# Normalised gated linear attention plus sink sliding-window attention block, float32

A Trainium2 kernel in Tile, and a series of changes to it. Each change is traced through the code, then its result is given.

Every large product goes through `gemm`, which loads weight chunks of up to KW = 2 row tiles by 512 columns into `raw`, splits them into `hi` and `lo` on ScalarE and VectorE, and accumulates three float32r matmuls per row tile into each of two PSUM tiles `acc`, one for each 128 tokens. The stationary operand is a transposed, equally split activation (`hT`, `oaT`, `obT` or `mT`), so the rows of `acc` are tokens and its columns are weight columns. `rstd` is computed from `ssq` and applied when the `acc` of an input projection is evacuated, so the input projections run on `x` scaled only by the gain. The linear attention builds its scores chunk by chunk from cumulative decays, the window attention uses an additive `mask` and a sink, and gates merge both into `ya` before the last product, the residual sum in `x2` and the final norm. Tile derives the semaphores and the slot reuse from the tile accesses.

## The reference

~~~python
import jax, jax.numpy as jnp
from jax import lax
import numpy as np
D_MODEL = 4096
BATCH = 1
SEQ = 256
DEPTH = 1
GLA_HEADS = 8
GLA_DK = 128
GLA_DV = 256
GLA_QK_WIDTH = GLA_HEADS * GLA_DK
GLA_V_WIDTH = GLA_HEADS * GLA_DV
GLA_DECAY_RANK = 16
GLA_GATE_NORMALIZER = 16.0
GLA_LOG_DECAY_MIN = -1.0
GLA_CHUNK = 64
SWA_Q_HEADS = 32
SWA_KV_HEADS = 8
SWA_HEAD_DIM = 64
SWA_WINDOW = 128
SWA_Q_WIDTH = SWA_Q_HEADS * SWA_HEAD_DIM
SWA_KV_WIDTH = SWA_KV_HEADS * SWA_HEAD_DIM
IN_SPLITS = (GLA_QK_WIDTH, GLA_QK_WIDTH, GLA_V_WIDTH, GLA_V_WIDTH, GLA_DECAY_RANK,
             SWA_Q_WIDTH, SWA_KV_WIDTH, SWA_KV_WIDTH, SWA_Q_WIDTH, D_MODEL, D_MODEL)
IN_WIDTH = sum(IN_SPLITS)
RMS_EPS = 1e-6
kernel_name = "gla_swa_sink_gated_hybrid"
def rms_norm(x, g):
    xf = x.astype(jnp.float32)
    y = xf * lax.rsqrt(jnp.mean(xf * xf, axis=-1, keepdims=True) + RMS_EPS)
    return (y * g.astype(jnp.float32)).astype(x.dtype)
def split_columns(z, sizes):
    out, off = [], 0
    for s in sizes:
        out.append(z[..., off:off + s])
        off += s
    return out
def gla_mix(q, k, v, log_a):
    B_, S_, H, DK = q.shape
    DV = v.shape[-1]
    C = GLA_CHUNK
    N = S_ // C
    def chunk(t):
        return t.astype(jnp.float32).reshape(B_, N, C, H, t.shape[-1]).transpose(0, 3, 1, 2, 4)
    qf = chunk(q) * (DK ** -0.5)
    kf, vf, la = chunk(k), chunk(v), chunk(log_a)
    b = jnp.cumsum(la, axis=3)
    b_ref = b[:, :, :, C // 2:C // 2 + 1]
    b_last = b[:, :, :, C - 1:C]
    A = jnp.einsum('bhnid,bhnjd->bhnij', qf * jnp.exp(b - b_ref), kf * jnp.exp(b_ref - b))
    causal = jnp.tril(jnp.ones((C, C), dtype=bool))
    A = jnp.where(causal, A, 0.0)
    o_intra = jnp.einsum('bhnij,bhnjv->bhniv', A, vf)
    q_inter = qf * jnp.exp(b)
    k_state = kf * jnp.exp(b_last - b)
    decay = jnp.exp(b_last[:, :, :, 0, :])
    def step(state, xs):
        qn, kn, vn, dn = xs
        o = jnp.einsum('bhcd,bhdv->bhcv', qn, state)
        state = dn[..., None] * state + jnp.einsum('bhcd,bhcv->bhdv', kn, vn)
        return state, o
    xs = (jnp.moveaxis(q_inter, 2, 0), jnp.moveaxis(k_state, 2, 0),
          jnp.moveaxis(vf, 2, 0), jnp.moveaxis(decay, 2, 0))
    s0 = jnp.zeros((B_, H, DK, DV), jnp.float32)
    _, o_inter = lax.scan(step, s0, xs)
    o = o_intra + jnp.moveaxis(o_inter, 0, 2)
    return o.transpose(0, 2, 3, 1, 4).reshape(B_, S_, H, DV)
def swa_sink_mix(q, k, v, sinks):
    B_, S_, HQ, HD = q.shape
    G = SWA_KV_HEADS
    R = HQ // G
    W = SWA_WINDOW
    N = S_ // W
    qb = q.astype(jnp.float32).reshape(B_, N, W, G, R, HD)
    def band(t):
        tp = jnp.pad(t.astype(jnp.float32), ((0, 0), (W, 0), (0, 0), (0, 0))).reshape(B_, N + 1, W, G, HD)
        return jnp.concatenate([tp[:, :-1], tp[:, 1:]], axis=2)
    kb, vb = band(k), band(v)
    s = jnp.einsum('bnqgrd,bnkgd->bngrqk', qb, kb) * (HD ** -0.5)
    qi = jnp.arange(W)[:, None]
    kj = jnp.arange(2 * W)[None, :]
    local = (kj > qi) & (kj <= qi + W)
    key_pos = jnp.arange(N)[:, None, None] * W + kj[None] - W
    valid = local[None] & (key_pos >= 0)
    s = jnp.where(valid[None, :, None, None], s, jnp.finfo(jnp.float32).min)
    sink = sinks.astype(jnp.float32).reshape(1, 1, G, R, 1, 1)
    m = jnp.maximum(jnp.max(s, axis=-1, keepdims=True), sink)
    p = jnp.exp(s - m)
    probs = p / (jnp.sum(p, axis=-1, keepdims=True) + jnp.exp(sink - m))
    o = jnp.einsum('bngrqk,bnkgd->bnqgrd', probs, vb)
    return o.reshape(B_, S_, HQ * HD)
def setup_inputs(seed: int = 0) -> dict:
    key = jax.random.key(seed)
    ks = jax.random.split(key, 13)
    f32 = jnp.float32
    x = jax.random.normal(ks[0], (BATCH, SEQ, D_MODEL), f32)
    norm_gains = 1.0 + 0.02 * jax.random.normal(ks[1], (DEPTH, D_MODEL), f32)
    w_in = jax.random.normal(ks[2], (DEPTH, D_MODEL, IN_WIDTH), f32) * D_MODEL ** -0.5
    b_gates = 0.1 * jax.random.normal(ks[3], (DEPTH, 2, D_MODEL), f32)
    w_decay_up = jax.random.normal(ks[4], (DEPTH, GLA_DECAY_RANK, GLA_QK_WIDTH), f32) * GLA_DECAY_RANK ** -0.5
    b_decay = 0.1 * jax.random.normal(ks[5], (DEPTH, GLA_QK_WIDTH), f32)
    gla_norm_gains = 1.0 + 0.02 * jax.random.normal(ks[6], (DEPTH, GLA_DV), f32)
    sinks = 0.5 * jax.random.normal(ks[7], (DEPTH, SWA_Q_HEADS), f32)
    w_gla_out = jax.random.normal(ks[8], (DEPTH, GLA_V_WIDTH, D_MODEL), f32) * GLA_V_WIDTH ** -0.5
    w_swa_out = jax.random.normal(ks[9], (DEPTH, SWA_Q_WIDTH, D_MODEL), f32) * SWA_Q_WIDTH ** -0.5
    w_out = jax.random.normal(ks[10], (DEPTH, D_MODEL, D_MODEL), f32) * D_MODEL ** -0.5
    final_norm_gain = 1.0 + 0.02 * jax.random.normal(ks[11], (D_MODEL,), f32)
    return {"x": x, "norm_gains": norm_gains, "w_in": w_in, "b_gates": b_gates,
            "w_decay_up": w_decay_up, "b_decay": b_decay, "gla_norm_gains": gla_norm_gains,
            "sinks": sinks, "w_gla_out": w_gla_out, "w_swa_out": w_swa_out,
            "w_out": w_out, "final_norm_gain": final_norm_gain}
def reference(x, norm_gains, w_in, b_gates, w_decay_up, b_decay, gla_norm_gains,
              sinks, w_gla_out, w_swa_out, w_out, final_norm_gain):
    B_, S_, _ = x.shape
    for l in range(DEPTH):
        h = rms_norm(x, norm_gains[l])
        z = h @ w_in[l]
        (gq, gk, gv, gg, gdec, sq, sk, sv, sg, ga, gb) = split_columns(z, IN_SPLITS)
        logit = (gdec @ w_decay_up[l] + b_decay[l]).astype(jnp.float32)
        log_a = jnp.maximum(jax.nn.log_sigmoid(logit) / GLA_GATE_NORMALIZER, GLA_LOG_DECAY_MIN)
        o_a = gla_mix(gq.reshape(B_, S_, GLA_HEADS, GLA_DK),
                      gk.reshape(B_, S_, GLA_HEADS, GLA_DK),
                      gv.reshape(B_, S_, GLA_HEADS, GLA_DV),
                      log_a.reshape(B_, S_, GLA_HEADS, GLA_DK))
        o_a = rms_norm(o_a, gla_norm_gains[l]).reshape(B_, S_, GLA_V_WIDTH).astype(x.dtype)
        y_a = (o_a * jax.nn.silu(gg)) @ w_gla_out[l]
        o_b = swa_sink_mix(sq.reshape(B_, S_, SWA_Q_HEADS, SWA_HEAD_DIM),
                           sk.reshape(B_, S_, SWA_KV_HEADS, SWA_HEAD_DIM),
                           sv.reshape(B_, S_, SWA_KV_HEADS, SWA_HEAD_DIM),
                           sinks[l]).astype(x.dtype)
        y_b = (o_b * jax.nn.silu(sg)) @ w_swa_out[l]
        merged = jax.nn.sigmoid(ga + b_gates[l, 0]) * y_a + jax.nn.sigmoid(gb + b_gates[l, 1]) * y_b
        x = x + merged @ w_out[l]
    return rms_norm(x, final_norm_gain)
_drawn_inputs = setup_inputs
def setup_inputs(seed=0):
    import zlib
    import numpy as np
    out = dict(_drawn_inputs(seed))
    spreads = {}
    factors = {'norm_gains': 3.466,
     'b_gates': 4.638,
     'b_decay': 4.143,
     'gla_norm_gains': 23.487,
     'sinks': 49.417,
     'final_norm_gain': 8.249}
    for name, (base, spread) in spreads.items():
        noise = np.random.default_rng([zlib.crc32(name.encode()), seed]).standard_normal(out[name].shape)
        drawn = base * np.exp(spread * noise) if base else spread * noise
        out[name] = __import__('jax').numpy.asarray(drawn.astype(out[name].dtype))
    for name, factor in factors.items():
        out[name] = (out[name] * factor).astype(out[name].dtype)
    return out
~~~

## The kernel

This version passes the check below.

~~~python
from contextlib import ExitStack
import concourse.bass as bass
import concourse.tile as tile
from concourse import mybir
from concourse._compat import with_exitstack
from concourse.masks import make_identity
F32 = mybir.dt.float32
F32R = mybir.dt.float32r
AF = mybir.ActivationFunctionType
ALU = mybir.AluOpType
AX = mybir.AxisListType
P = 128
S = 256
NT = S // P
DM = 4096
NB = 512
KT = DM // P
KW = 2
GH, DK, DV = 8, 128, 256
RANK = 16
CH = 64
HQ, HKV, HD = 32, 8, 64
OKT = 2048 // P
NBLK = DM // NB
EPS = 1e-6
STG = 3
NEG = -3.4028234663852886e38
BLOCKS = []
for _g in range(2):
    BLOCKS += [("gq", _g), ("gk", _g)]
    for _p in range(2):
        BLOCKS += [("gv", 2 * _g + _p), ("gg", 2 * _g + _p)]
BLOCKS += [("sk", 0), ("sv", 0)]
for _i in range(4):
    BLOCKS += [("sq", _i), ("sg", _i)]
for _n in range(NBLK):
    BLOCKS += [("ga", _n), ("gb", _n)]
BLOCK_AT = {b: i for i, b in enumerate(BLOCKS)}
@with_exitstack
def trunk_kernel(
    ctx: ExitStack,
    tc: tile.TileContext,
    xT: bass.AP,
    x: bass.AP,
    win: bass.AP,
    wdec: bass.AP,
    wgla: bass.AP,
    wswa: bass.AP,
    wout: bass.AP,
    gin: bass.AP,
    bgates: bass.AP,
    wup: bass.AP,
    bdec: bass.AP,
    gng: bass.AP,
    sinks: bass.AP,
    gfin: bass.AP,
    out: bass.AP,
):
    nc = tc.nc
    const = ctx.enter_context(tc.tile_pool(name="const", bufs=1))
    big = ctx.enter_context(tc.tile_pool(name="big", bufs=1))
    stage = ctx.enter_context(tc.tile_pool(name="stage", bufs=STG))
    acc_ps = ctx.enter_context(tc.tile_pool(name="acc_ps", bufs=4, space=bass.MemoryType.PSUM))
    ps = ctx.enter_context(tc.tile_pool(name="ps", bufs=4, space=bass.MemoryType.PSUM))
    def pst(name):
        return ps.tile([P, 512], F32, tag="ps", name=name)
    ident = const.tile([P, P], F32, name="ident")
    make_identity(nc, ident)
    gin_sb = const.tile([P, KT], F32, name="gin_sb")
    nc.scalar.dma_start(gin_sb, gin)
    rstd = const.tile([P, NT], F32, name="rstd")
    ones = const.tile([P, 1], F32, name="ones")
    nc.gpsimd.memset(ones, 1.0)
    nc.scalar.copy(rstd, ones.broadcast_to([P, NT]))
    mhalf = const.tile([P, NT * 4], F32, name="mhalf")
    nc.gpsimd.memset(mhalf, -0.5)
    def rms_scale(o, ssum, n):
        nc.vector.tensor_scalar(o, ssum, 1.0 / n, EPS, ALU.mult, ALU.add)
        nc.gpsimd.tensor_tensor(o, o, mhalf[:, : o.shape[1]], ALU.pow)
    hT = big.tile([P, KT, 2, S], F32R, tag="hT", name="hT")
    xsb = big.tile([P, KT, S], F32, tag="oT", name="xsb")
    def first_inputs(gp, ssq):
        def before(k0, n):
            with tc.high_priority(PRIO):
                if k0 < 4 or k0 % 4 == 0:
                    m = n if k0 < 4 else 4
                    nc.sync.dma_start(xsb[:, k0 : k0 + m, :], xT[:, k0 : k0 + m, :])
                for kt in range(k0, k0 + n):
                    g = gin_sb[:, kt : kt + 1]
                    nc.scalar.activation(hT[:, kt, 0, :], xsb[:, kt, :], AF.Copy, scale=g)
                    nc.vector.scalar_tensor_tensor(
                        hT[:, kt, 1, :], xsb[:, kt, :], g, hT[:, kt, 0, :].bitcast(F32), ALU.mult, ALU.subtract
                    )
            xr = xsb[:, k0 : k0 + n, :]
            if k0 < KW:
                nc.scalar.activation(ssq[:, k0 : k0 + n, :], xr, AF.Square)
                return
            sq = gp.tile([P, KW, S], F32, tag="sq", name=f"sq{k0}", bufs=2)
            nc.scalar.activation(sq, xr, AF.Square)
            nc.gpsimd.tensor_tensor(ssq, ssq, sq, ALU.add)
        return before
    PRIO = 400
    WHOLE = [(k, KW) for k in range(0, KT, KW)]
    RAMP = [(k, 1) for k in range(KW)] + WHOLE[1:]
    def gemm(name, lhs, w, nkt, before=None, chunks=WHOLE, trail=0, hold=None):
        acc = [acc_ps.tile([P, NB], F32, tag="acc", name=f"{name}_a{t}") for t in range(NT)]
        def products(t, k0, n, hi, lo):
            ts = slice(t * P, (t + 1) * P)
            for i in range(n):
                kt = k0 + i
                lh, ll = lhs[:, kt, 0, ts], lhs[:, kt, 1, ts]
                nc.tensor.matmul(acc[t], lh, hi[:, i, :], start=kt == 0, stop=False)
                nc.tensor.matmul(acc[t], lh, lo[:, i, :], start=False, stop=False)
                nc.tensor.matmul(acc[t], ll, hi[:, i, :], start=False, stop=kt == nkt - 1)
        chunks = [c for c in chunks if c[0] < nkt]
        held = []
        for ci, (k0, n) in enumerate(chunks):
            left = len(chunks) - ci
            if before is not None:
                before(k0, n)
            with tc.high_priority(PRIO):
                raw = stage.tile([P, n, NB], F32, tag="raw", name=f"{name}_r{k0}", bufs=4)
                nc.sync.dma_start(raw, w[k0 // KW][:, k0 % KW : k0 % KW + n, :])
                if STG < left <= trail:
                    hi, lo = hold[:, trail - left, 0], hold[:, trail - left, 1]
                else:
                    hi = stage.tile([P, n, NB], F32R, tag="hi", name=f"{name}_h{k0}")
                    lo = stage.tile([P, n, NB], F32R, tag="lo", name=f"{name}_l{k0}")
                nc.scalar.copy(hi, raw)
                nc.vector.tensor_tensor(lo, raw, hi.bitcast(F32), ALU.subtract)
            products(0, k0, n, hi, lo)
            if left <= trail:
                held.append((k0, n, hi, lo))
            else:
                products(1, k0, n, hi, lo)
        for h in held:
            products(1, *h)
        return acc
    def zblock(kind, i, **kw):
        return gemm(f"{kind}{i}", hT, win[BLOCK_AT[kind, i]], KT, **kw)
    def rs(t):
        return rstd[:, t : t + 1]
    def split_to(dst, src_ps):
        hi, lo = dst
        nc.scalar.copy(hi, src_ps)
        nc.vector.tensor_tensor(lo, src_ps, hi.bitcast(F32), ALU.subtract)
    def transpose_split(oT, kt0, src, nk, name):
        for k2 in range(0, nk, 2):
            tp = pst(f"{name}_t{k2}")
            for k in range(2):
                for t in range(NT):
                    c = (k2 + k) * P
                    nc.tensor.transpose(
                        tp[:, k * S + t * P : k * S + (t + 1) * P], src[:, t, c : c + P], ident
                    )
            v = tp.rearrange("p (k s) -> p k s", k=2)
            ks = slice(kt0 + k2, kt0 + k2 + 2)
            split_to((oT[:, ks, 0, :], oT[:, ks, 1, :]), v)
    with tc.tile_pool(name="gla", bufs=1) as gp:
        ssq = gp.tile([P, KW, S], F32, name="ssq")
        q0 = zblock("gq", 0, before=first_inputs(gp, ssq), chunks=RAMP)
        k0 = zblock("gk", 0)
        oaT = big.tile([P, OKT, 2, S], F32R, tag="oT", name="oaT")
        xps = pst("xps")
        for t in range(NT):
            for i in range(KW):
                nc.tensor.matmul(
                    xps[:, t : t + 1], ssq[:, i, t * P : (t + 1) * P], ones, start=i == 0, stop=i == KW - 1
                )
        rms_scale(rstd, xps[:, 0:NT], DM)
        wd_raw = stage.tile([P, KT, RANK], F32, tag="raw", name="wd_raw", bufs=4)
        nc.sync.dma_start(wd_raw, wdec)
        wd = gp.tile([P, KT, 2, RANK], F32R, name="wd")
        nc.scalar.copy(wd[:, :, 0, :], wd_raw)
        nc.vector.tensor_tensor(wd[:, :, 1, :], wd_raw, wd[:, :, 0, :].bitcast(F32), ALU.subtract)
        dps = pst("dps")
        for kt in range(KT):
            nc.tensor.matmul(
                dps[0 : 2 * RANK, :], wd[:, kt], hT[:, kt], start=kt == 0, stop=kt == KT - 1
            )
        gd = gp.tile([2 * RANK, S], F32, name="gd")
        nc.scalar.copy(gd, dps[0 : 2 * RANK, 0:S])
        nc.vector.tensor_tensor(gd, gd, dps[0 : 2 * RANK, S : 2 * S], ALU.add)
        rps = pst("rps")
        for t in range(NT):
            rb = gp.tile([P, 2 * RANK], F32, name=f"rb{t}")
            nc.vector.tensor_copy(rb, rs(t).broadcast_to([P, 2 * RANK]))
            nc.tensor.matmul(rps[0 : 2 * RANK, t * P : (t + 1) * P], rb, ident, start=True, stop=True)
        nc.vector.tensor_tensor(gd, gd, rps[0 : 2 * RANK, 0:S], ALU.mult)
        wup_sb = gp.tile([2 * RANK, GH * DK], F32, name="wup_sb")
        nc.scalar.dma_start(wup_sb[0:RANK, :], wup)
        nc.scalar.dma_start(wup_sb[RANK : 2 * RANK, :], wup)
        bdec_sb = gp.tile([P, GH], F32, name="bdec_sb")
        nc.scalar.dma_start(bdec_sb, bdec)
        gng_sb = gp.tile([P, DV], F32, name="gng_sb")
        nc.scalar.dma_start(gng_sb, gng.partition_broadcast(P))
        cmask = gp.tile([P, S], F32, name="cmask")
        nc.gpsimd.memset(cmask, 1.0)
        nc.gpsimd.memset(cmask.rearrange("p (n c) -> p n c", c=CH)[:, :, 0:1], 0.0)
        def headsT(name, acc, scale):
            zt = gp.tile([P, NT, NB], F32, tag="zt", name=f"{name}_z")
            for t in range(NT):
                nc.scalar.activation(zt[:, t, :], acc[t], AF.Copy, scale=rs(t))
            o = gp.tile([P, 4, S], F32, tag=name[:2], name=f"{name}T")
            for j2 in range(2):
                tp = pst(f"{name}_tp{j2}")
                for j in range(2):
                    for t in range(NT):
                        c = (j2 * 2 + j) * P
                        nc.tensor.transpose(
                            tp[:, j * S + t * P : j * S + (t + 1) * P], zt[:, t, c : c + P], ident
                        )
                nc.vector.tensor_scalar(
                    o[:, 2 * j2 : 2 * j2 + 2, :].rearrange("p h s -> p (h s)"), tp, scale, None, ALU.mult
                )
            return o
        def ch(ap):
            return ap.rearrange("p h (n c) -> p (h n) c", c=CH)
        for g in range(2):
            accq = q0 if g == 0 else zblock("gq", g)
            qT = headsT(f"gq{g}", accq, DK**-0.5)
            l = gp.tile([P, 4, S], F32, tag="e0", name=f"l{g}")
            for j2 in range(2):
                lp = pst(f"lp{g}{j2}")
                for j in range(2):
                    h = g * 4 + j2 * 2 + j
                    nc.tensor.matmul(
                        lp[:, j * S : (j + 1) * S], wup_sb[:, h * DK : (h + 1) * DK], gd, start=True, stop=True
                    )
                for j in range(2):
                    h = g * 4 + j2 * 2 + j
                    nc.vector.tensor_scalar(
                        l[:, j2 * 2 + j, :], lp[:, j * S : (j + 1) * S], bdec_sb[:, h : h + 1], None, ALU.add
                    )
            a = gp.tile([P, 4, S], F32, tag="e1", name=f"a{g}")
            nc.vector.scalar_tensor_tensor(a, l, -1.0, l, ALU.mult, ALU.max)
            nc.scalar.activation(a, a, AF.Exp, scale=-1.0)
            nc.scalar.activation(a, a, AF.Ln, bias=1.0)
            nc.vector.scalar_tensor_tensor(l, l, 0.0, a, ALU.min, ALU.subtract)
            nc.vector.tensor_scalar(l, l, 1.0 / 16.0, -1.0, ALU.mult, ALU.max)
            b = gp.tile([P, 4, S], F32, tag="b", name=f"b{g}")
            for j in range(4):
                nc.vector.tensor_tensor_scan(b[:, j, :], cmask, l[:, j, :], 0.0, ALU.mult, ALU.add)
            b3 = ch(b)
            acck = k0 if g == 0 else zblock("gk", g)
            kT = headsT(f"gk{g}", acck, 1.0)
            qs = gp.tile([P, 4, S], F32, tag="qs", name=f"qs{g}")
            ks = gp.tile([P, 4, S], F32, tag="ks", name=f"ks{g}")
            d = gp.tile([P, 4, S], F32, tag="e0", name=f"d{g}")
            e = gp.tile([P, 4, S], F32, tag="e1", name=f"e{g}_0")
            nc.vector.tensor_tensor(
                ch(d), b3, b3[:, :, CH // 2 : CH // 2 + 1].broadcast_to([P, 16, CH]), ALU.subtract
            )
            nc.scalar.activation(e, d, AF.Exp)
            nc.vector.tensor_tensor(qs, qT, e, ALU.mult)
            e = gp.tile([P, 4, S], F32, tag="e1", name=f"e{g}_1")
            nc.scalar.activation(e, d, AF.Exp, scale=-1.0)
            nc.vector.tensor_tensor(ks, kT, e, ALU.mult)
            e = gp.tile([P, 4, S], F32, tag="e1", name=f"e{g}_2")
            nc.scalar.activation(e, b, AF.Exp)
            nc.vector.tensor_tensor(qT, qT, e, ALU.mult)
            dec = gp.tile([P, 4, 4], F32, tag="dec", name=f"dec{g}")
            nc.vector.tensor_copy(
                dec, e.rearrange("p h (n c) -> p h n c", c=CH)[:, :, :, CH - 1]
            )
            d = gp.tile([P, 4, S], F32, tag="e0", name=f"d{g}_1")
            nc.vector.tensor_tensor(
                ch(d), b3[:, :, CH - 1 : CH].broadcast_to([P, 16, CH]), b3, ALU.subtract
            )
            nc.scalar.activation(d, d, AF.Exp)
            nc.vector.tensor_tensor(kT, kT, d, ALU.mult)
            k2 = gp.tile([P, 4, 2 * CH], F32, tag="k2", name=f"k2{g}")
            k3 = gp.tile([P, 4, 2 * CH], F32, tag="k3", name=f"k3{g}")
            nc.vector.tensor_tensor(
                k2[:, :, 0:CH], kT[:, :, 0:CH], dec[:, :, 1:2].broadcast_to([P, 4, CH]), ALU.mult
            )
            nc.vector.tensor_copy(k2[:, :, CH:], kT[:, :, CH : 2 * CH])
            nc.vector.tensor_tensor(k3, k2, dec[:, :, 2:3].broadcast_to([P, 4, 2 * CH]), ALU.mult)
            for p in range(2):
                pi = 2 * g + p
                accv = zblock("gv", pi)
                v = gp.tile([P, NT, 2 * DV], F32, tag="v", name=f"v{pi}")
                for t in range(NT):
                    nc.scalar.activation(v[:, t, :], accv[t], AF.Copy, scale=rs(t))
                accg = None
                oraw = gp.tile([P, 2, NT, DV], F32, tag="oraw", name=f"oraw{pi}")
                ss = gp.tile([P, 2 * NT], F32, tag="ss", name=f"ss{pi}")
                for j in range(2):
                    h = p * 2 + j
                    ap_ = pst(f"at{pi}{j}")
                    def c(n):
                        return slice(n * CH, (n + 1) * CH)
                    def mm(cols, rows, lhsT, rhs):
                        nc.tensor.matmul(ap_[rows, cols], lhsT, rhs, start=True, stop=True)
                    top, bot, al = slice(0, CH), slice(CH, P), slice(0, P)
                    mm(c(0), al, ks[:, h, 0:P], qs[:, h, c(0)])
                    mm(c(1), top, kT[:, h, c(0)], qT[:, h, c(1)])
                    mm(c(1), bot, ks[:, h, c(1)], qs[:, h, c(1)])
                    mm(c(2), al, k2[:, h, :], qT[:, h, c(2)])
                    mm(c(3), al, k3[:, h, :], qT[:, h, c(3)])
                    mm(c(4), al, ks[:, h, P:S], qs[:, h, c(2)])
                    mm(c(5), top, kT[:, h, c(2)], qT[:, h, c(3)])
                    mm(c(5), bot, ks[:, h, c(3)], qs[:, h, c(3)])
                    at = gp.tile([P, 3, P], F32, tag="at", name=f"ats{pi}{j}", bufs=2)
                    nc.vector.tensor_copy(at.rearrange("p a b -> p (a b)"), ap_[:, 0 : 3 * P])
                    for blk in (0, 2):
                        nc.gpsimd.affine_select(
                            out=at[:, blk, :], in_=at[:, blk, :], pattern=[[1, P]],
                            compare_op=ALU.is_ge, fill=0.0, base=0, channel_multiplier=-1,
                        )
                    vh = slice(j * DV, (j + 1) * DV)
                    op = pst(f"op{pi}{j}")
                    nc.tensor.matmul(op[:, 0:DV], at[:, 0, :], v[:, 0, vh], start=True, stop=True)
                    nc.tensor.matmul(op[:, DV:], at[:, 1, :], v[:, 0, vh], start=True, stop=False)
                    nc.tensor.matmul(op[:, DV:], at[:, 2, :], v[:, 1, vh], start=False, stop=True)
                    nc.vector.tensor_copy(oraw[:, j].rearrange("p t d -> p (t d)"), op)
                    for t in range(NT):
                        jk = gp.tile([P, DV], F32, tag="jk", name=f"jk{pi}{j}{t}")
                        nc.scalar.activation(
                            jk, oraw[:, j, t, :], AF.Square, accum_out=ss[:, j * NT + t : j * NT + t + 1]
                        )
                rms_scale(ss, ss, DV)
                accg = zblock("gg", pi)
                gt = gp.tile([P, NT, 2 * DV], F32, tag="gt", name=f"gt{pi}")
                for t in range(NT):
                    nc.scalar.activation(gt[:, t, :], accg[t], AF.Sigmoid, scale=rs(t))
                    nc.vector.scalar_tensor_tensor(gt[:, t, :], accg[t], rs(t), gt[:, t, :], ALU.mult, ALU.mult)
                gt4 = gt.rearrange("p t (h d) -> p t h d", d=DV)
                for j in range(2):
                    for t in range(NT):
                        ov = oraw[:, j, t, :]
                        nc.vector.scalar_tensor_tensor(
                            ov, ov, ss[:, j * NT + t : j * NT + t + 1], gng_sb, ALU.mult, ALU.mult
                        )
                        nc.vector.tensor_tensor(gt4[:, t, j, :], ov, gt4[:, t, j, :], ALU.mult)
                transpose_split(oaT, pi * 4, gt, 4, f"oa{pi}")
    late = ctx.enter_context(tc.tile_pool(name="late", bufs=1))
    ya = late.tile([P, NT, DM], F32, tag="ya", name="ya")
    with tc.tile_pool(name="swa", bufs=1) as sp:
        mask = sp.tile([P, 3, P], F32, name="mask")
        nc.gpsimd.memset(mask, 0.0)
        for blk, op, base, cm, st in ((0, ALU.is_ge, 0, 1, -1), (1, ALU.is_gt, 0, -1, 1), (2, ALU.is_ge, 0, 1, -1)):
            nc.gpsimd.affine_select(
                out=mask[:, blk, :], in_=mask[:, blk, :], pattern=[[st, P]], compare_op=op,
                fill=NEG, base=base, channel_multiplier=cm,
            )
        mask2 = mask.rearrange("p a b -> p (a b)")
        sink_sb = sp.tile([P, HQ], F32, name="sink_sb")
        nc.scalar.dma_start(sink_sb, sinks.partition_broadcast(P))
        def pairsT(name, acc, tag):
            zt = sp.tile([P, NT, NB], F32, tag="zt", name=f"{name}_z")
            for t in range(NT):
                nc.scalar.activation(zt[:, t, :], acc[t], AF.Copy, scale=rs(t))
            o = sp.tile([P, 4, S], F32, tag=tag, name=f"{name}T")
            for j2 in range(2):
                tp = pst(f"{name}_tp{j2}")
                for j in range(2):
                    for t in range(NT):
                        c = (j2 * 2 + j) * P
                        nc.tensor.transpose(
                            tp[:, j * S + t * P : j * S + (t + 1) * P], zt[:, t, c : c + P], ident
                        )
                nc.vector.tensor_copy(o[:, 2 * j2 : 2 * j2 + 2, :].rearrange("p h s -> p (h s)"), tp)
            return o
        kT = pairsT("sk0", zblock("sk", 0), "kT")
        accv = zblock("sv", 0)
        v = sp.tile([P, NT, NB], F32, tag="sv", name="sv")
        for t in range(NT):
            nc.scalar.activation(v[:, t, :], accv[t], AF.Copy, scale=rs(t))
        for n in range(NBLK):
            acc = gemm(f"ya{n}", oaT, wgla[n], OKT)
            for t in range(NT):
                nc.scalar.copy(ya[:, t, n * NB : (n + 1) * NB], acc[t])
        obT = big.tile([P, OKT, 2, S], F32R, tag="oT", name="obT")
        for i in range(4):
            qT = pairsT(f"sq{i}", zblock("sq", i), "qT")
            on = sp.tile([P, NT, NB], F32, tag="on", name=f"on{i}")
            for a in range(2):
                s4 = sp.tile([P, 4, 3 * P], F32, tag="s4", name=f"s4_{i}{a}", bufs=2)
                for jj in range(2):
                    j = a * 2 + jj
                    for half in range(2):
                        hs = slice(half * HD, (half + 1) * HD)
                        sps = pst(f"s{i}{j}{half}")
                        nc.tensor.matmul(sps[:, 0:P], qT[hs, j, 0:P], kT[hs, i, 0:P], start=True, stop=True)
                        nc.tensor.matmul(sps[:, P : 3 * P], qT[hs, j, P:S], kT[hs, i, :], start=True, stop=True)
                        nc.vector.scalar_tensor_tensor(
                            s4[:, jj * 2 + half, :], sps[:, 0 : 3 * P], HD**-0.5, mask2, ALU.mult, ALU.add
                        )
                mx = sp.tile([P, 4, 2], F32, tag="mx", name=f"mx{i}{a}")
                sm = sp.tile([P, 4, 2], F32, tag="sm", name=f"sm{i}{a}")
                es = sp.tile([P, 4, 2], F32, tag="es", name=f"es{i}{a}")
                q0_ = (i * 2 + a) * 4
                sk_b = sink_sb[:, q0_ : q0_ + 4].unsqueeze(2).broadcast_to([P, 4, 2])
                nc.vector.tensor_reduce(mx[:, :, 0], s4[:, :, 0:P], AX.X, ALU.max)
                nc.vector.tensor_reduce(mx[:, :, 1], s4[:, :, P:], AX.X, ALU.max)
                nc.vector.tensor_tensor(mx, mx, sk_b, ALU.max)
                nc.vector.tensor_scalar(mx, mx, -1.0, None, ALU.mult)
                nc.vector.tensor_tensor(es, sk_b, mx, ALU.add)
                for k in range(4):
                    for t, cs in ((0, slice(0, P)), (1, slice(P, 3 * P))):
                        nc.scalar.activation(
                            s4[:, k, cs], s4[:, k, cs], AF.Exp, bias=mx[:, k, t : t + 1],
                            accum_out=sm[:, k, t : t + 1],
                        )
                nc.scalar.activation(es, es, AF.Exp)
                nc.vector.tensor_tensor(sm, sm, es, ALU.add)
                nc.vector.reciprocal(sm, sm)
                ops = pst(f"so{i}{a}")
                op4 = ops.rearrange("p (k t d) -> p k t d", k=4, t=NT)
                for k in range(4):
                    kv = 2 * i + (k % 2)
                    vs = slice(kv * HD, (kv + 1) * HD)
                    tp = pst(f"pt{i}{a}{k}")
                    for m in range(3):
                        nc.tensor.transpose(tp[:, m * P : (m + 1) * P], s4[:, k, m * P : (m + 1) * P], ident)
                    pT = sp.tile([P, 3, P], F32, tag="pT", name=f"pT{i}{a}{k}", bufs=2)
                    if k % 2:
                        nc.vector.tensor_copy(pT.rearrange("p a b -> p (a b)"), tp[:, 0 : 3 * P])
                    else:
                        nc.scalar.copy(pT.rearrange("p a b -> p (a b)"), tp[:, 0 : 3 * P])
                    nc.tensor.matmul(op4[:, k, 0, :], pT[:, 0, :], v[:, 0, vs], start=True, stop=True)
                    nc.tensor.matmul(op4[:, k, 1, :], pT[:, 1, :], v[:, 0, vs], start=True, stop=False)
                    nc.tensor.matmul(op4[:, k, 1, :], pT[:, 2, :], v[:, 1, vs], start=False, stop=True)
                nc.vector.tensor_tensor(
                    on[:, :, a * 256 : (a + 1) * 256].rearrange("p t (k d) -> p k t d", d=HD),
                    op4,
                    sm.unsqueeze(3).broadcast_to([P, 4, NT, HD]),
                    ALU.mult,
                )
            accg = zblock("sg", i)
            for t in range(NT):
                sg = sp.tile([P, NB], F32, tag="sg", name=f"sg{i}{t}")
                nc.scalar.activation(sg, accg[t], AF.Sigmoid, scale=rs(t))
                nc.vector.scalar_tensor_tensor(sg, accg[t], rs(t), sg, ALU.mult, ALU.mult)
                nc.vector.tensor_tensor(on[:, t, :], on[:, t, :], sg, ALU.mult)
            transpose_split(obT, i * 4, on, 4, f"ob{i}")
    def merged(n):
        transpose_split(mT, n * 4, ya[:, :, n * NB : (n + 1) * NB], 4, f"m{n}")
    with tc.tile_pool(name="mrg", bufs=1) as mp:
        for n in range(NBLK):
            cs = slice(n * NB, (n + 1) * NB)
            sig = []
            for w, kind in enumerate(("ga", "gb")):
                bt = mp.tile([P, NB], F32, tag=f"bt{w}", name=f"bt{w}{n}", bufs=2)
                nc.scalar.dma_start(bt, bgates[w, cs].partition_broadcast(P))
                acc = zblock(kind, n)
                sgm = mp.tile([P, NT, NB], F32, tag=f"sgm{w}", name=f"sgm{w}{n}")
                for t in range(NT):
                    nc.vector.scalar_tensor_tensor(sgm[:, t, :], acc[t], rs(t), bt, ALU.mult, ALU.add)
                    nc.scalar.activation(sgm[:, t, :], sgm[:, t, :], AF.Sigmoid)
                sig.append(sgm)
            if n == NBLK - 1:
                mT = big.tile([P, KT, 2, S], F32R, tag="hT", name="mT")
                for m in range(n):
                    merged(m)
            for t in range(NT):
                nc.vector.tensor_tensor(ya[:, t, cs], ya[:, t, cs], sig[0][:, t, :], ALU.mult)
            acc = gemm(f"yb{n}", obT, wswa[n], OKT)
            for t in range(NT):
                nc.vector.tensor_tensor(sig[1][:, t, :], acc[t], sig[1][:, t, :], ALU.mult)
                nc.vector.tensor_tensor(ya[:, t, cs], ya[:, t, cs], sig[1][:, t, :], ALU.add)
    with tc.tile_pool(name="fin", bufs=1) as fp:
        gf = fp.tile([P, DM], F32, name="gf")
        nc.scalar.dma_start(gf, gfin.partition_broadcast(P))
        hold = None
        x2 = big.tile([P, NT, DM], F32, tag="oT", name="x2")
        st = fp.tile([P, NT, NBLK], F32, name="st")
        for n in range(NBLK):
            cs = slice(n * NB, (n + 1) * NB)
            xt = fp.tile([P, NT, NB], F32, tag="xt", name=f"xt{n}", bufs=2)
            nc.scalar.dma_start(xt, x[:, cs].rearrange("(t p) c -> p t c", p=P))
            if n == NBLK - 1:
                hold = late.tile([P, 4, 2, KW, NB], F32R, tag="ya", name="hold")
            acc = gemm(
                f"o{n}", mT, wout[n], KT,
                before=(lambda k0, _: merged(NBLK - 1) if k0 == 8 else None) if n == 0 else None,
                trail=STG + 4 if n == NBLK - 1 else 0, hold=hold,
            )
            for t in range(NT):
                nc.vector.tensor_tensor(x2[:, t, cs], acc[t], xt[:, t, :], ALU.add)
                nc.scalar.activation(xt[:, t, :], x2[:, t, cs], AF.Square, accum_out=st[:, t, n : n + 1])
                if n < NBLK - 1:
                    nc.vector.tensor_tensor(x2[:, t, cs], x2[:, t, cs], gf[:, cs], ALU.mult)
        for t in range(NT):
            sf = fp.tile([P, 1], F32, name=f"sf{t}")
            nc.vector.tensor_reduce(sf, st[:, t, :], AX.X, ALU.add)
            rms_scale(sf, sf, DM)
            at = 0
            for c, w in enumerate((512, 1024, 1024, 1024, 512)):
                os = slice(at, at + w)
                at += w
                if at == DM:
                    nc.vector.scalar_tensor_tensor(x2[:, t, os], x2[:, t, os], sf, gf[:, os], ALU.mult, ALU.mult)
                elif c % 2 == 0:
                    nc.vector.tensor_scalar(x2[:, t, os], x2[:, t, os], sf, None, ALU.mult)
                else:
                    nc.scalar.activation(x2[:, t, os], x2[:, t, os], AF.Copy, scale=sf)
                nc.sync.dma_start(out[t * P : (t + 1) * P, os], x2[:, t, os])
def _tiles(w, nblk):
    import numpy as np
    k = w.shape[0]
    w = w.reshape(k // (KW * P), KW, P, nblk, NB)
    return np.ascontiguousarray(w.transpose(3, 0, 2, 1, 4))
def kernel(**inputs):
    import numpy as np
    import concourse.bacc as bacc
    from concourse.bass_utils import run_bass_kernel_spmd as run
    i = {k: np.asarray(v) for k, v in inputs.items()}
    x = i["x"][0]
    w = i["w_in"][0]
    sizes = [("gq", 1024), ("gk", 1024), ("gv", 2048), ("gg", 2048), ("gd", RANK), ("sq", 2048),
             ("sk", 512), ("sv", 512), ("sg", 2048), ("ga", DM), ("gb", DM)]
    at, off = {}, 0
    for name, n in sizes:
        at[name] = off
        off += n
    heads = np.array([8 * g + 4 * half + j for g in range(4) for j in range(4) for half in range(2)])
    hcols = (heads[:, None] * HD + np.arange(HD)[None]).ravel()
    cols = []
    for kind, n in BLOCKS:
        c = np.arange(n * NB, (n + 1) * NB)
        if kind in ("sq", "sg"):
            c = hcols[c]
        cols.append(at[kind] + c)
    cols = np.concatenate(cols)
    arrays = {
        "xT": np.ascontiguousarray(x.T.reshape(KT, P, S).transpose(1, 0, 2)),
        "x": np.ascontiguousarray(x),
        "win": _tiles(w[:, cols], len(BLOCKS)),
        "wdec": np.ascontiguousarray(
            w[:, at["gd"] : at["gd"] + RANK].reshape(KT, P, RANK).transpose(1, 0, 2)
        ),
        "wgla": _tiles(i["w_gla_out"][0], NBLK),
        "wswa": _tiles(i["w_swa_out"][0][hcols], NBLK),
        "wout": _tiles(i["w_out"][0], NBLK),
        "gin": np.ascontiguousarray(i["norm_gains"][0].reshape(KT, P).T),
        "bgates": np.ascontiguousarray(i["b_gates"][0]),
        "wup": np.ascontiguousarray(i["w_decay_up"][0]),
        "bdec": np.ascontiguousarray(i["b_decay"][0].reshape(GH, DK).T),
        "gng": np.ascontiguousarray(i["gla_norm_gains"][0]),
        "sinks": np.ascontiguousarray(i["sinks"][0][heads]),
        "gfin": np.ascontiguousarray(i["final_norm_gain"]),
    }
    nc = bacc.Bacc("TRN2", target_bir_lowering=False, num_devices=1)
    args = [
        nc.dram_tensor(f"in_{k}_dram", a.shape, mybir.dt.from_np(a.dtype), kind="ExternalInput").ap()
        for k, a in arrays.items()
    ]
    o = nc.dram_tensor("out_0_dram", (S, DM), F32, kind="ExternalOutput").ap()
    with tile.TileContext(nc) as tc:
        trunk_kernel(tc, *args, o)
    r = run(nc, [{f"in_{k}_dram": a for k, a in arrays.items()}], core_ids=[0])
    return r.results[0]["out_0_dram"].reshape(1, S, DM)
~~~

## The check

Each version is built for the chip and then run in the instruction-level simulator with its race detector on. The run must end, and the outputs must be finite and agree with the reference within bounds. A version can fail by a data race (a PSUM bank conflict among them), a semaphore race, a deadlock, NaN or inf, wrong values, a read of memory that it has not written, or a refusal by the build. The simulator fills memory that was never written with NaN and refuses most reads of bytes that still belong to an earlier tile. Tile gives a tile its slot at its first write; tiles of one tag take their slots in the order in which the code first writes them, while other ready work may be reordered; a deadlock over slots is found when the kernel is built.

## Change 1, to the kernel above

~~~diff
--- before.py
+++ after.py
@@ -109,9 +109,9 @@
             for i in range(n):
                 kt = k0 + i
                 lh, ll = lhs[:, kt, 0, ts], lhs[:, kt, 1, ts]
-                nc.tensor.matmul(acc[t], lh, hi[:, i, :], start=kt == 0, stop=False)
-                nc.tensor.matmul(acc[t], lh, lo[:, i, :], start=False, stop=False)
-                nc.tensor.matmul(acc[t], ll, hi[:, i, :], start=False, stop=kt == nkt - 1)
+                nc.tensor.matmul(acc[t], lh, hi[:, i, ::-1], start=kt == 0, stop=False)
+                nc.tensor.matmul(acc[t], lh, lo[:, i, ::-1], start=False, stop=False)
+                nc.tensor.matmul(acc[t], ll, hi[:, i, ::-1], start=False, stop=kt == nkt - 1)
         chunks = [c for c in chunks if c[0] < nkt]
         held = []
         for ci, (k0, n) in enumerate(chunks):
@@ -501,7 +501,7 @@
     import numpy as np
     k = w.shape[0]
     w = w.reshape(k // (KW * P), KW, P, nblk, NB)
-    return np.ascontiguousarray(w.transpose(3, 0, 2, 1, 4))
+    return np.ascontiguousarray(w[..., ::-1].transpose(3, 0, 2, 1, 4))
 def kernel(**inputs):
     import numpy as np
     import concourse.bacc as bacc
~~~

The change makes `_tiles` store each block's NB columns in reverse order, and makes the three matmuls of `products` read `hi` and `lo` with a step of minus one. Two things are to be checked: whether `hi[:, i, ::-1]` and `lo[:, i, ::-1]` address exactly the NB written elements of row `i`, `hold` slices included, and whether every array that `products` multiplies, and no other, comes from `_tiles`.

`hi` and `lo` have shape [P, n, NB], so `hi[:, i, ::-1]` starts at element 511 of row i and steps down to element 0: 512 elements, each once, all inside the row. `nc.scalar.copy(hi, raw)` and the subtraction into `lo` write those same rows whole. In the last block `trail` is 7, and for the chunks with `left` from 7 to 4, `hold[:, trail - left, 0]` and `hold[:, trail - left, 1]` are [P, KW, NB] slices at indices 0 to 3, and the same row arithmetic applies. The reversed operand is the third argument, the moving one; `lh`, `ll` and `acc[t]` keep step one.

`gemm` receives `win`, `wgla`, `wswa` or `wout`, and all four come from `_tiles`. `wdec` and `wup` skip `_tiles`, and their matmuls into `dps` and `lp` stand outside `products`.

A stored position q holds block column 511 - q. Output column j is fed by position 511 - j, which is block column 511 - (511 - j) = j. Each column of `acc` sums its original terms in the original `kt` order.

Verdict: it passes the check.

Result: the version passed the check.

## Change 2, to the kernel above

~~~diff
--- before.py
+++ after.py
@@ -77,6 +77,9 @@
     def rms_scale(o, ssum, n):
         nc.vector.tensor_scalar(o, ssum, 1.0 / n, EPS, ALU.mult, ALU.add)
         nc.gpsimd.tensor_tensor(o, o, mhalf[:, : o.shape[1]], ALU.pow)
+    def back(t):
+        end = S - 1 - t * P
+        return slice(end, end - P if end >= P else None, -1)
     hT = big.tile([P, KT, 2, S], F32R, tag="hT", name="hT")
     xsb = big.tile([P, KT, S], F32, tag="oT", name="xsb")
     def first_inputs(gp, ssq):
@@ -105,7 +108,7 @@
     def gemm(name, lhs, w, nkt, before=None, chunks=WHOLE, trail=0, hold=None):
         acc = [acc_ps.tile([P, NB], F32, tag="acc", name=f"{name}_a{t}") for t in range(NT)]
         def products(t, k0, n, hi, lo):
-            ts = slice(t * P, (t + 1) * P)
+            ts = back(t) if lhs is hT else slice(t * P, (t + 1) * P)
             for i in range(n):
                 kt = k0 + i
                 lh, ll = lhs[:, kt, 0, ts], lhs[:, kt, 1, ts]
@@ -165,7 +168,7 @@
         for t in range(NT):
             for i in range(KW):
                 nc.tensor.matmul(
-                    xps[:, t : t + 1], ssq[:, i, t * P : (t + 1) * P], ones, start=i == 0, stop=i == KW - 1
+                    xps[:, t : t + 1], ssq[:, i, back(t)], ones, start=i == 0, stop=i == KW - 1
                 )
         rms_scale(rstd, xps[:, 0:NT], DM)
         wd_raw = stage.tile([P, KT, RANK], F32, tag="raw", name="wd_raw", bufs=4)
@@ -179,8 +182,8 @@
                 dps[0 : 2 * RANK, :], wd[:, kt], hT[:, kt], start=kt == 0, stop=kt == KT - 1
             )
         gd = gp.tile([2 * RANK, S], F32, name="gd")
-        nc.scalar.copy(gd, dps[0 : 2 * RANK, 0:S])
-        nc.vector.tensor_tensor(gd, gd, dps[0 : 2 * RANK, S : 2 * S], ALU.add)
+        nc.scalar.copy(gd, dps[0 : 2 * RANK, S - 1 :: -1])
+        nc.vector.tensor_tensor(gd, gd, dps[0 : 2 * RANK, 2 * S - 1 : S - 1 : -1], ALU.add)
         rps = pst("rps")
         for t in range(NT):
             rb = gp.tile([P, 2 * RANK], F32, name=f"rb{t}")
@@ -525,7 +528,7 @@
         cols.append(at[kind] + c)
     cols = np.concatenate(cols)
     arrays = {
-        "xT": np.ascontiguousarray(x.T.reshape(KT, P, S).transpose(1, 0, 2)),
+        "xT": np.ascontiguousarray(x[::-1].T.reshape(KT, P, S).transpose(1, 0, 2)),
         "x": np.ascontiguousarray(x),
         "win": _tiles(w[:, cols], len(BLOCKS)),
         "wdec": np.ascontiguousarray(
~~~

The change stores `xT` with its tokens reversed, and reads `hT`, `ssq` and `dps` backwards through `back(t)` or explicit slices of step minus one. Two things are to be checked: whether `back(t)` selects, for both values of `t`, the stored positions of tokens `t * P` to `t * P + P - 1` in ascending token order, and whether both halves of `dps` reach `gd` in the token order of `rps`.

Stored position s holds token 255 - s. `back(0)` is `slice(255, 127, -1)`, positions 255 to 128, which are tokens 0 to 127; `back(1)` has `end` = 127, below P, so its stop is `None` and it takes positions 127 to 0, tokens 128 to 255. In `dps`, `S - 1 :: -1` covers columns 255 to 0 and `2 * S - 1 : S - 1 : -1` covers 511 to 256, so both halves reach `gd` in the token order of `rps`. The selections are right.

What decides is the role of the operand. In `nc.tensor.matmul(acc[t], lh, hi[:, i, :], start=kt == 0, stop=False)` the second argument is `lhsT`, the stationary operand. With `ts = back(t)`, `lh` has a free step of -1 over 128 elements. The compiler back end reads the stationary operand back to front itself, and it accepts no negative free step there.

The first call of `products`, for `q0` with t = 0 and kt = 0, builds exactly this matmul, so the build stops there. `ssq[:, i, back(t)]` is stationary too and breaks the same rule, but its matmul is traced only after `q0` and `k0`.

Verdict: the build refuses it.

Result: the version was refused by the build.

~~~text
AssertionError: matmul: the stationary operand (lhsT) lowers to [[16384, 128], [-1, 128]], whose free dimension has a negative step; the compiler back end reads the stationary operand back to front, so lhsT cannot be reversed (the compiler back end: "RHS AP cannot have negative stride")
  line 164, in trunk_kernel: q0 = zblock("gq", 0, before=first_inputs(gp, ssq), chunks=RAMP)
  line 143, in zblock: return gemm(f"{kind}{i}", hT, win[BLOCK_AT[kind, i]], KT, **kw)
  line 134, in gemm: products(0, k0, n, hi, lo)
  line 115, in products: nc.tensor.matmul(acc[t], lh, hi[:, i, :], start=kt == 0, stop=False)
~~~

## Change 3, to the kernel above

~~~diff
--- before.py
+++ after.py
@@ -525,7 +525,7 @@
         cols.append(at[kind] + c)
     cols = np.concatenate(cols)
     arrays = {
-        "xT": np.ascontiguousarray(x.T.reshape(KT, P, S).transpose(1, 0, 2)),
+        "xT": np.ascontiguousarray(x[::-1].T.reshape(KT, P, S).transpose(1, 0, 2)),
         "x": np.ascontiguousarray(x),
         "win": _tiles(w[:, cols], len(BLOCKS)),
         "wdec": np.ascontiguousarray(
~~~

The change stores `xT` with its tokens in reverse order, while `x` and `trunk_kernel` stay as they were. Two things are to be checked: whether the token order of `hT` agrees with the order that `tensor_tensor_scan`, the `affine_select` calls and `mask` assume, and whether each row of `acc` from `mT` belongs to the same token as the row of `xt` added to it in `x2`.

`first_inputs` copies `xT` position by position into `hT`, so position s of `hT`, and row s of every projection, holds token 255 - s. `ssq` and `rstd` follow the same positions, so the norm itself stays consistent. `tensor_tensor_scan` sums `l` over ascending positions in each 64-wide chunk, which is now from later tokens to earlier ones. The `affine_select` on `at` keeps query position >= key position, and blocks 0 and 2 of `mask` do the same. Query position 10, token 245, therefore sees positions 0 to 10, tokens 255 to 245, where the reference lets it see only token 245 and those before it. Both mixers run against time.

`mT` inherits this order through `ya`, so row p of `acc[t]` in the last `gemm` belongs to token 255 - (128t + p). `xt` is loaded from `x` by `x[:, cs].rearrange("(t p) c -> p t c", p=P)`, so its row p is token 128t + p.

The add into `x2` joins the residual of token 0 with the update of token 255. Since s = 255 - s has no integer solution, no output row pairs correctly.

Verdict: it gives wrong values.

Result: the version gave wrong values.

~~~text
output 0 (1, 256, 4096): relative error 1.415e+00 (under 2e-2 is asked for); farthest at (0, 201, 1410): 31.7398681640625 for -33.39183044433594
~~~
